# A change to a kernel

A Trainium2 kernel in Tile. Each change is traced through the code before it is run; then its result is given, and at the end why.

## The inputs

From the reference program:

~~~python
D_MODEL = 1024
BATCH = 1
SEQ = 256
DEPTH = 1
CTX_LEN = 256
GRID_W = 64
EPS = 1e-6
ATT_HEADS = 8
ATT_KV_HEADS = 2
ATT_GROUP = ATT_HEADS // ATT_KV_HEADS
HEAD_DIM = 64
WINDOW = 128
ATT_BLOCK = 128
ROPE_BASE = 10000.0
AXIS_ROT = HEAD_DIM // 2
GLA_HEADS = 4
GLA_DK = 64
GLA_DV = 128
GLA_RANK = 16
GLA_TAU = 16.0
GLA_CHUNK = 64
N_EXPERTS = 32
TOP_K = 4
D_FF = D_MODEL
SWIGLU_ALPHA = 1.702
SWIGLU_LIMIT = 7.0
MOE_BLOCK = 256
ATT_W = ATT_HEADS * HEAD_DIM
ATT_KV_W = ATT_KV_HEADS * HEAD_DIM
GLA_K_W = GLA_HEADS * GLA_DK
GLA_V_W = GLA_HEADS * GLA_DV
IN_SPLITS = (ATT_W, ATT_KV_W, ATT_KV_W, GLA_K_W, GLA_K_W, GLA_V_W, GLA_V_W, GLA_RANK, GLA_RANK, D_MODEL, D_MODEL)
C_IN = sum(IN_SPLITS)
kernel_name = 'hybrid_swa_gla_moe_dit_layer'
_drawn_inputs = setup_inputs
def setup_inputs(seed: int = 0) -> dict:
    key = jax.random.key(seed)
    ks = jax.random.split(key, 26)
    D = D_MODEL
    def nrm(k, shape, scale):
        return jax.random.normal(k, shape, jnp.float32) * scale
    return {
        'x': nrm(ks[0], (BATCH, SEQ, D), 1.0),
        'c': nrm(ks[1], (BATCH, D), 1.0),
        'ctx': nrm(ks[2], (BATCH, CTX_LEN, D), 1.0),
        'c_ctx': nrm(ks[3], (D,), 1.0),
        'w_mod': nrm(ks[4], (DEPTH, D, 6 * D), 0.5 * D ** -0.5),
        'b_mod': nrm(ks[5], (DEPTH, 6 * D), 0.02),
        'norm1': 1.0 + nrm(ks[6], (DEPTH, D), 0.02),
        'norm2': 1.0 + nrm(ks[7], (DEPTH, D), 0.02),
        'w_in': nrm(ks[8], (DEPTH, D, C_IN), D ** -0.5),
        'q_norm': 1.0 + nrm(ks[9], (DEPTH, HEAD_DIM), 0.02),
        'k_norm': 1.0 + nrm(ks[10], (DEPTH, HEAD_DIM), 0.02),
        'attn_sink': nrm(ks[11], (DEPTH, ATT_HEADS), 0.5),
        'w_alpha_f': nrm(ks[12], (DEPTH, GLA_RANK, GLA_K_W), GLA_RANK ** -0.5),
        'b_alpha_f': nrm(ks[13], (DEPTH, GLA_K_W), 0.1),
        'w_alpha_b': nrm(ks[14], (DEPTH, GLA_RANK, GLA_K_W), GLA_RANK ** -0.5),
        'b_alpha_b': nrm(ks[15], (DEPTH, GLA_K_W), 0.1),
        'gla_norm': 1.0 + nrm(ks[16], (DEPTH, GLA_DV), 0.02),
        'w_branch_attn': nrm(ks[17], (DEPTH, ATT_W, D), ATT_W ** -0.5),
        'w_branch_gla': nrm(ks[18], (DEPTH, GLA_V_W, D), GLA_V_W ** -0.5),
        'w_out': nrm(ks[19], (DEPTH, D, D), D ** -0.5),
        'w_router': nrm(ks[20], (DEPTH, D, N_EXPERTS), D ** -0.5),
        'b_router': nrm(ks[21], (DEPTH, N_EXPERTS), 0.01),
        'w_exp_in': nrm(ks[22], (DEPTH, N_EXPERTS, D, 2 * D_FF), D ** -0.5),
        'b_exp_in': nrm(ks[23], (DEPTH, N_EXPERTS, 2 * D_FF), 0.02),
        'w_exp_out': nrm(ks[24], (DEPTH, N_EXPERTS, D_FF, D), D_FF ** -0.5),
        'b_exp_out': nrm(ks[25], (DEPTH, N_EXPERTS, D), 0.02),
    }
def setup_inputs(seed=0):
    import zlib
    import numpy as np
    out = dict(_drawn_inputs(seed))
    spreads = {}
    factors = {'norm1': 5.628,
     'norm2': 14.253,
     'q_norm': 8.0,
     'k_norm': 8.0,
     'attn_sink': 8.0,
     'w_alpha_f': 3.387,
     'b_alpha_f': 7.138,
     'w_alpha_b': 2.835,
     'b_alpha_b': 6.562,
     'gla_norm': 8.0,
     'b_router': 50.217,
     'b_exp_in': 31.187,
     'b_exp_out': 64.0}
    for name, (base, spread) in spreads.items():
        noise = np.random.default_rng([zlib.crc32(name.encode()), seed]).standard_normal(out[name].shape)
        drawn = base * np.exp(spread * noise) if base else spread * noise
        out[name] = jnp.asarray(drawn.astype(out[name].dtype))
    for name, factor in factors.items():
        out[name] = (out[name] * factor).astype(out[name].dtype)
    return out
~~~

## The kernel

This version passes the check below. Parts that the changes do not touch are left out, as marked.

~~~python
import numpy as np
import concourse.bass as bass
import concourse.tile as tile
from concourse import mybir
from concourse.bass import ds
F32 = mybir.dt.float32
F32R = mybir.dt.float32r
BF16 = mybir.dt.bfloat16
U8 = mybir.dt.uint8
U32 = mybir.dt.uint32
I32 = mybir.dt.int32
AF = mybir.ActivationFunctionType
ALU = mybir.AluOpType
AX = mybir.AxisListType
PSUM = bass.MemoryType.PSUM
DRAM = bass.MemoryType.DRAM
P = 128
D = 1024
KB = D // P
NE = 32
CAP = 64
EPS = 1e-6
LV = (64, 32, 16, 8, 4, 2, 1)
NLV = len(LV)
NLC = 2 * NLV + 1
def _shape_constants():
# ... lines 27 to 36 left out
    iot = np.tile(np.arange(32, dtype=f), (P, 1))
    slot = np.tile(np.arange(1, CAP + 1, dtype=f), (P, 1))
# ... lines 39 to 44 left out
    qf, kf, qb, kb = [], [], [], []
# ... lines 46 to 57 left out
    oth = [tt > ii, tt < ii, np.ones((P, P), bool)]
# ... lines 59 to 62 left out
def layer(tc, t, dbg=None):
# ... lines 64 to 67 left out
    def dump(name, ap):
        if dbg and name in dbg:
            sp.dma_start(dbg[name], ap)
    cst = es.enter_context(tc.tile_pool(name="cst", bufs=1))
    dram = es.enter_context(tc.tile_pool(name="dram", bufs=1, space=DRAM))
    wp = es.enter_context(tc.tile_pool(name="wp", bufs=2))
    NRAW = 4
    split_pool = [None]
    def raw_load(src, name):
        r = wp.tile(list(src.shape), F32, tag="raw", name=name, bufs=NRAW)
        sp.dma_start(r, src)
        return r
    def split(r, name, lo_eng=None):
        h = split_pool[0].tile(list(r.shape), F32R, tag="wh", name=name + "h")
        l = split_pool[0].tile(list(r.shape), F32R, tag="wl", name=name + "l")
        act.activation(h, r, AF.Copy)
        (lo_eng or dve).tensor_sub(l, r, h.bitcast(F32))
        return h, l
    def kchunks(w, c0, n, name):
        out = []
        for q in range(w.shape[0] // 512):
            out.append(raw_load(w[q * 512:(q + 1) * 512, c0:c0 + n].rearrange("(k p) n -> p k n", p=P), f"{name}{q}"))
        return out
    cf = cst.tile([P, 544], F32, name="cf")
    cb = cst.tile([P, 640], BF16, name="cb")
# ... lines 93 to 98 left out
    ones = cst.tile([P, P], F32, name="ones")
    dve.memset(ones, 1.0)
    half = cst.tile([P, 32], F32, name="half")
    dve.memset(half, -0.5)
    def rstd(out, ss, n, tmp):
        dve.tensor_scalar(tmp, ss, 1.0 / n, EPS, op0=ALU.mult, op1=ALU.add)
        pool.tensor_tensor(out, tmp, half[:, 0:out.shape[1]], op=ALU.pow)
    mid, sub = ExitStack(), ExitStack()
    bx = mid.enter_context(tc.tile_pool(name="bx", bufs=1))
    split_pool[0] = mid.enter_context(tc.tile_pool(name="spl", bufs=2))
    mx = sub.enter_context(tc.tile_pool(name="mx", bufs=1, side="right"))
    v2n = [0]
    def v2(shape, name, dt=F32):
        v2n[0] += 1
        return mx.tile(shape, dt, tag="v2", name=f"{name}_{v2n[0]}", bufs=8)
    pj = mid.enter_context(tc.tile_pool(name="pj", bufs=4, space=PSUM))
    ms = mid.enter_context(tc.tile_pool(name="ms", bufs=4, space=PSUM))
    def bank(pool_=None, tag="ms", name="b"):
        return (pool_ or ms).tile([P, 512], F32, tag=tag, name=name)
    sm = mx.tile([P, P], F32, name="sm")
# ... lines 119 to 122 left out
    off, at = {}, 0
# ... lines 124 to 128 left out
    for i in range(4):
        src = t["x"][0] if i < 2 else t["ctx"][0]
        xi = mx.tile([P, D], F32, tag="u4", name=f"xin{i}", bufs=2)
        act.dma_start(xi, src[(i % 2) * P:(i % 2 + 1) * P])
        xt.append(xi)
    cbs = mx.tile([P, 640], F32, tag="sq", name="cbs")
# ... lines 135 to 140 left out
    smT = mx.tile([P, at], F32, name="smT")
    dve.tensor_copy(smT, smp[:, 0:at])
    cs = mx.tile([P, 16], F32, name="cs")
# ... lines 144 to 146 left out
    c4 = mx.tile([P, KB, 4], F32R, name="c4")
# ... lines 148 to 150 left out
    ss = mx.tile([P, 4], F32, name="ss")
    rx = mx.tile([P, 4], F32, name="rx")
    tx = mx.tile([P, 4], F32, name="tx")
    xnT = bx.tile([P, KB, 512], F32, tag="t1", name="xnT")
    for i in range(4):
        sq = mx.tile([P, D], F32, tag="sq", name=f"sq{i}")
# ... lines 157 to 178 left out
    m4 = bx.tile([4, 2 * D], F32, tag="acc", name="m4")
# ... lines 180 to 182 left out
    s4 = mx.tile([4, 2], F32, name="s4")
    act.dma_start(s4, t["s4"])
    mtp = bank(name="mtp")
    for n in range(16):
        pe.matmul(mtp[:, 2 * n:2 * n + 2], m4[:, n * P:(n + 1) * P], s4, start=True, stop=True)
    md = mx.tile([P, 16, 2], F32, name="md")
    ob = off["bm"]
    dve.tensor_tensor(md, mtp[:, 0:32].rearrange("p (n s) -> p n s", s=2),
                      smT[:, ob:ob + 16].unsqueeze(2).to_broadcast([P, 16, 2]), op=ALU.add)
    on = off["n1"]
    dve.scalar_tensor_tensor(md[:, 8:16], md[:, 8:16], 1.0,
                             smT[:, on:on + 8].unsqueeze(2).to_broadcast([P, 8, 2]), op0=ALU.add, op1=ALU.mult)
    hh = bx.tile([P, KB, 512], F32R, tag="hh", name="hh")
    hl = bx.tile([P, KB, 512], F32R, tag="hl", name="hl")
    win = t["w_in"][0]
    for k in range(KB):
        hk = v2([P, 512], "hk")
        for s in range(2):
            dve.tensor_scalar(hk[:, s * 256:(s + 1) * 256], xnT[:, k, s * 256:(s + 1) * 256],
                              md[:, 8 + k, s:s + 1], md[:, k, s:s + 1], op0=ALU.mult, op1=ALU.add)
        act.activation(hh[:, k], hk, AF.Copy)
        dve.tensor_sub(hl[:, k], hk, hh[:, k].bitcast(F32))
    mrow = dram.tile([1, 4 * D], F32, name="mrow")
    bml = t["b_mod"]
    def late_mod(half_):
        name = f"ml{half_}"
        acc = bx.tile([P, 2 * D], F32, tag="acc", name=name)
        c0 = 2 * D * (1 + half_)
        for k in range(KB):
            r = raw_load(wmod[k * P:(k + 1) * P, c0:c0 + 2 * D], f"{name}{k}")
            if k == 0:
                act.activation(acc, r, AF.Copy, scale=csv[:, k, 0:1])
            else:
                act.activation(r, r, AF.Copy, scale=csv[:, k, 0:1])
                pool.tensor_add(acc, acc, r)
            yield
        brow = raw_load(bml[:, c0:c0 + 2 * D], name + "b")
        for n in range(4):
            b = bank(pj, "pj", f"{name}p{n}")
            pe.matmul(b[0:1], ones[:, 0:1], acc[:, n * 512:(n + 1) * 512], start=True, stop=True)
            dve.tensor_add(brow[:, n * 512:(n + 1) * 512], b[0:1], brow[:, n * 512:(n + 1) * 512])
        act.dma_start(mrow[:, c0 - 2 * D:c0], brow)
        yield
    from itertools import chain
    late = chain(late_mod(0), late_mod(1))
    def late_step(n=1):
        for _ in range(n):
            next(late, None)
    def proj(c0, n, tiles, ctx_n, name, evac):
        ch = kchunks(win, c0, n, name)
        bs = [bank(pj, "pj", f"{name}_{i}") for i in tiles]
        for q, r in enumerate(ch):
            for kk in range(4):
                k = 4 * q + kk
                if kk % 2 == 0:
                    h, l = split(r[:, kk:kk + 2], f"{name}{k}")
                for a, w, last in ((hh, h, False), (hh, l, False), (hl, h, True)):
                    for i, b in zip(tiles, bs):
                        m = n if i < 2 else ctx_n
                        pe.matmul(b[:, 0:m], a[:, k, i * P:(i + 1) * P], w[:, kk % 2, 0:m],
                                  start=k == 0 and a is hh and w is h, stop=k == KB - 1 and last)
        for i, b in zip(tiles, bs):
            evac(i, b)
    gk = mx.tile([P, 4, 256], F32, tag="gk", name="gk")
    gv = mx.tile([P, 4, 512], F32, name="gv")
    gq = mx.tile([P, 2, 256], F32, tag="gq", name="gq")
    akv = mx.tile([P, 4, 256], F32, name="akv")
    aq = mx.tile([P, 2, 512], F32, tag="u4", name="aq", bufs=2)
    sgr = mx.tile([P, 2, 512], F32, tag="sq", name="sgr")
    def silu(i, c0, src):
        d = sgr[:, i, c0:c0 + 256]
        act.activation(d, src, AF.Tanh, scale=0.5)
        dve.scalar_tensor_tensor(d, d, 1.0, src, op0=ALU.add, op1=ALU.mult)
    def ev1(i, b):
        act.activation(gk[:, i], b[:, 0:256], AF.Copy)
        dve.tensor_copy(gv[:, i, 0:256], b[:, 256:512])
    def ev2(i, b):
        dve.tensor_copy(gv[:, i, 256:512], b[:, 0:256])
        if i < 2:
            silu(i, 0, b[:, 256:512])
    def ev3(i, b):
        dve.tensor_copy(akv[:, i], b[:, 0:256])
        if i < 2:
            act.activation(gq[:, i], b[:, 256:512], AF.Copy)
    def ev4(i, b):
        act.activation(aq[:, i], b, AF.Copy)
    def ev5(i, b):
        silu(i, 256, b[:, 0:256])
    wlr = mx.tile([P, KB, 32], F32, name="wlr")
    act.dma_start(wlr, win[:, 2304:2336].rearrange("(k p) n -> p k n", p=P))
    wlh = mx.tile([P, 2, KB, 32], F32R, name="wlh")
    pool.tensor_copy(wlh[:, 0], wlr)
    pool.tensor_sub(wlh[:, 1], wlr, wlh[:, 0].bitcast(F32))
    wal = mx.tile([33, 512], F32, name="wal")
    dve.memset(wal, 0.0)
# ... lines 278 to 280 left out
    act.dma_start(wal[32:33, 256:512], t["b_alpha_b"])
    proj(1024, 512, (0, 1, 2, 3), 512, "pa", ev1)
    lrp = bank(name="lrp")
    for k in range(KB):
        for x, (w, a) in enumerate(((0, hh), (0, hl), (1, hh))):
            pe.matmul(lrp[0:32], wlh[:, w, k], a[:, k], start=k == 0 and x == 0, stop=k == KB - 1 and x == 2)
    lrT = mx.tile([33, 512], F32, name="lrT")
    dve.memset(lrT[32:33], 1.0)
    act.activation(lrT[0:32], lrp[0:32], AF.Copy)
    clr = bx.tile([P, 33 * P], F32R, tag="lsg", name="clr")
    cls = [raw_load(t["cl"][:, a:min(a + 2048, 33 * P)], f"cl{a}") for a in range(0, 33 * P, 2048)]
    for j, r in enumerate(cls):
        act.activation(clr[:, j * 2048:j * 2048 + r.shape[1]], r, AF.Copy)
    cmk = mx.tile([P, NLV, P], U8, name="cmk")
    cms = raw_load(t["cm"], "cms")
    pool.tensor_copy(cmk, cms.rearrange("p (l n) -> p l n", l=NLV))
    las = bx.tile([P, 2, 4, 512], F32R, tag="t1", name="las")
    for i in range(4):
        zp = bank(name=f"zp{i}")
        pe.matmul(zp, lrT[:, i * P:(i + 1) * P], wal, start=True, stop=True)
        za = v2([P, 512], "za")
        dve.tensor_scalar(za, zp, -1.0, None, op0=ALU.mult)
        dve.tensor_tensor(za, za, zp, op=ALU.min)
        act.activation(za, za, AF.Exp)
        act.activation(za, za, AF.Ln, bias=1.0)
        dve.scalar_tensor_tensor(za, zp, 0.0, za, op0=ALU.min, op1=ALU.subtract)
        act.activation(las[:, 0, i], za, AF.Copy)
        dve.tensor_sub(las[:, 1, i], za, las[:, 0, i].bitcast(F32))
    proj(1536, 512, (0, 1, 2, 3), 256, "pc", ev2)
    late_step(2)
    proj(512, 512, (0, 1, 2, 3), 256, "pb", ev3)
    late_step(2)
    proj(0, 512, (0, 1), 0, "pe", ev4)
    late_step(2)
    lc = lambda d, j, n=1: clr[:, (d * NLC + j) * P:(d * NLC + j + n) * P]
    oth = lambda j: clr[:, (2 * NLC + j) * P:(2 * NLC + j + 1) * P]
    st = {}
    for d in range(2):
        seqs = (2, 3) if d == 0 else (3, 2)
        sp_ = [bank(name=f"st{d}{f}") for f in range(2)]
        lat_i = 0 if d == 0 else 1
        ke = {}
        for i, later in ((seqs[0], seqs[1]), (seqs[1], None), (lat_i, None)):
            eb = bank(name=f"ke{d}{i}")
            mm = [(oth(d), i)] + ([(oth(2), later)] if later is not None else [])
            for x, (cm_, ti) in enumerate(mm):
                for hl_ in range(2):
                    pe.matmul(eb[:, 0:256], cm_, las[:, hl_, ti, d * 256:(d + 1) * 256],
                              start=x == 0 and hl_ == 0, stop=x == len(mm) - 1 and hl_ == 1)
            kf = v2([P, 256], "kf")
            act.activation(kf, eb[:, 0:256], AF.Exp)
            dve.tensor_mul(kf, kf, gk[:, i])
            ke[i] = kf
            for f in range(2):
                pe.matmul(sp_[f][:, 0:256] if i >= 2 else sp_[f][:, 256:512], kf[:, f * P:(f + 1) * P],
                          gv[:, i, f * 256:(f + 1) * 256], start=i == seqs[0] or i < 2, stop=i != seqs[0],
                          skip_group_check=True)
        for f in range(2):
            s = mx.tile([P, 2, 2, P], F32, name=f"S{d}{f}")
            pool.memset(s, 0.0)
            for hd in range(2):
                dve.tensor_copy(s[hd * 64:hd * 64 + 64, :, hd],
                                sp_[f][hd * 64:hd * 64 + 64].rearrange("p (a h n) -> p a h n", a=2, h=2)[:, :, hd])
            st[d, f] = s
    qk, A, qfs = {}, {}, {}
    for i in range(2):
        qkp = bank(name=f"qkp{i}")
        for f in range(2):
            pe.transpose(qkp[:, 2 * f * P:(2 * f + 1) * P], gq[:, i, f * P:(f + 1) * P], ident)
            pe.transpose(qkp[:, (2 * f + 1) * P:(2 * f + 2) * P], gk[:, i, f * P:(f + 1) * P], ident)
        qk[i] = mx.tile([P, 2, 2, P], F32, name=f"qkT{i}")
        qv = qkp.rearrange("p (f w n) -> p f w n", f=2, w=2)
        act.activation(qk[i][:, :, 0], qv[:, :, 0], AF.Copy, scale=0.125)
        dve.tensor_copy(qk[i][:, :, 1], qv[:, :, 1])
    proj(2048, 256, (0, 1), 0, "pd", ev5)
    late_step(1)
    gn = mx.tile([P, P], F32, name="gn")
    act.dma_start(gn, t["gla_norm"].to_broadcast([P, P]))
    dve.tensor_scalar(gn, gn, 0.5, None, op0=ALU.mult)
    dve.tensor_mul(sgr.rearrange("p i (h n) -> p (i h) n", h=4), sgr.rearrange("p i (h n) -> p (i h) n", h=4),
                   gn.unsqueeze(1).to_broadcast([P, 8, P]))
    brT = bx.tile([P, 4, 4, 256], F32R, tag="t1", name="brT")
    og = mx.tile([P, 2, 512], F32, tag="u4", name="og", bufs=2)
    gs = mx.tile([P, 2, 4], F32, name="gs")
    gr_ = mx.tile([P, 2, 4], F32, name="gr_")
    def to_branch(src, i, which):
        b = bank(name=f"tb{which}{i}")
        for k in range(4):
            pe.transpose(b[:, k * P:(k + 1) * P], src[:, k * P:(k + 1) * P], ident)
        bv = b.rearrange("p (k n) -> p k n", k=4)
        h = brT[:, 2 * which, :, i * P:(i + 1) * P]
        act.activation(h, bv, AF.Copy)
        dve.tensor_tensor(brT[:, 2 * which + 1, :, i * P:(i + 1) * P], bv, h.bitcast(F32), op=ALU.subtract)
    def gla_units():
        for i in range(2):
            A[i] = mx.tile([P, 2, 2, P], F32, name=f"A{i}")
            la = lambda d, hl_, f, i=i: las[:, hl_, i, d * 256 + f * P:d * 256 + (f + 1) * P]
            for g in range(4):
                n = 2 if g < 3 else 1
                Es = []
                for f in range(2):
                    qkf = qk[i][:, f]
                    eb = bank(name=f"e{i}{f}{g}")
                    for x in range(4):
                        pe.matmul(eb[:, 0:2 * n * P], la(x // 2, x % 2, f), lc(x // 2, 4 * g, 2 * n), start=x == 0, stop=x == 3)
                    if g == 3:
                        for x in range(4):
                            pe.matmul(eb[:, (2 + x // 2) * P:(3 + x // 2) * P], la(x // 2, x % 2, f), lc(x // 2, 14),
                                      start=x % 2 == 0, stop=x % 2 == 1)
                    E = v2([P, 2, 2, P], f"E{i}{f}{g}")
                    act.activation(E, eb.rearrange("p (l w n) -> p l w n", l=2, w=2), AF.Exp)
                    if g < 3:
                        dve.tensor_mul(E, E, qkf.unsqueeze(1).to_broadcast([P, 2, 2, P]))
                    else:
                        s = st[i, f]
                        col = E[:, 1, 0, P - 1:P] if i == 0 else E[:, 1, 1, 0:1]
                        dve.scalar_tensor_tensor(s[:, 1], s[:, 0], col, s[:, 1], op0=ALU.mult, op1=ALU.add)
                        qf = mx.tile([P, 2, P], F32, name=f"qf{i}{f}")
                        dve.tensor_mul(qf, E[:, 1], qkf[:, 0].unsqueeze(1).to_broadcast([P, 2, P]))
                        qfs[i, f] = qf
                        dve.tensor_mul(E[:, 0], E[:, 0], qkf)
                        dve.tensor_scalar(E[:, 1, 0], qkf[:, 0], 2.0, None, op0=ALU.mult)
                        dve.tensor_copy(E[:, 1, 1], qkf[:, 1])
                    Es.append(E)
                for hd in range(2):
                    lo = hd * 64
                    ab = bank(name=f"a{i}{g}{hd}")
                    for j in range(2):
                        for f in range(2):
                            pe.matmul(ab[:, (2 * j + f) * P:(2 * j + f + 1) * P], Es[f][lo:lo + 64, j, 1],
                                      Es[f][lo:lo + 64, j, 0], start=True, stop=True)
                    for j in range(2):
                        src = ab[:, j * 256:(j + 1) * 256].rearrange("p (f n) -> p f n", f=2)
                        if g + j == 0:
                            act.activation(A[i][:, hd], src, AF.Copy)
                        else:
                            dve.copy_predicated(A[i][:, hd], cmk[:, 2 * g + j - 1].unsqueeze(1).to_broadcast([P, 2, P]), src)
                yield
        for i in range(2):
            ob_ = bank(name=f"og{i}")
            for hd in range(4):
                f, h2_ = hd // 2, hd % 2
                o = ob_[:, hd * P:(hd + 1) * P]
                pe.matmul(o, A[i][:, h2_, f], gv[:, i, hd * P:(hd + 1) * P], start=True, stop=False)
                pe.matmul(o, qfs[i, f][:, 0], st[0, f][:, 0 if i == 0 else 1, h2_], start=False, stop=False)
                pe.matmul(o, qfs[i, f][:, 1], st[1, f][:, 1 if i == 0 else 0, h2_], start=False, stop=True)
            sq = v2([P, 512], f"gsq{i}")
            act.activation(sq, ob_, AF.Square)
            dve.tensor_reduce(gs[:, i], sq.rearrange("p (h n) -> p h n", h=4), axis=AX.X, op=ALU.add)
            dve.tensor_scalar(gs[:, i], gs[:, i], 1.0 / 128, EPS, op0=ALU.mult, op1=ALU.add)
            pool.tensor_tensor(gr_[:, i], gs[:, i], half[:, 0:4], op=ALU.pow)
            dve.tensor_tensor(og[:, i].rearrange("p (h n) -> p h n", h=4), ob_.rearrange("p (h n) -> p h n", h=4),
                              gr_[:, i].unsqueeze(2).to_broadcast([P, 4, P]), op=ALU.mult)
            dve.tensor_mul(og[:, i], og[:, i], sgr[:, i])
            to_branch(og[:, i], i, 1)
            yield
    qn = mx.tile([P, 2, 64], F32, name="qn")
    act.dma_start(qn[:, 0], t["q_norm"].to_broadcast([P, 64]))
    act.dma_start(qn[:, 1], t["k_norm"].to_broadcast([P, 64]))
    snk = mx.tile([P, 8], F32, name="snk")
    act.dma_start(snk, t["attn_sink"].to_broadcast([P, 8]))
    tab = mx.tile([P, 2, 2, 2, 64], F32, name="tab")
    for w in range(2):
        g = qn[:, w]
        gsw = qn[:, w].rearrange("p (a h n) -> p a h n", a=2, h=2)
        dve.tensor_mul(tab[:, w, 0], rc.rearrange("p (i n) -> p i n", i=2), g.unsqueeze(1).to_broadcast([P, 2, 64]))
        for h_ in range(2):
            for i in range(2):
# ... lines 449 to 451 left out
    def rope(dst, src, w, i, nh):
        c_, s_ = tab[:, w, 0, i], tab[:, w, 1, i]
        tmp = v2([P, nh, 64], "rt")
        sv = src.rearrange("p h (a f n) -> p h a f n", a=2, f=2)
        tv = tmp.rearrange("p h (a f n) -> p h a f n", a=2, f=2)
        sw = s_.rearrange("p (a f n) -> p a f n", a=2, f=2)
        for f in range(2):
            dve.tensor_tensor(tv[:, :, :, f], sv[:, :, :, 1 - f],
                              sw[:, :, f].unsqueeze(1).to_broadcast([P, nh, 2, 16]), op=ALU.mult)
        dve.tensor_mul(dst, src, c_.unsqueeze(1).to_broadcast([P, nh, 64]))
        dve.tensor_add(dst, dst, tmp)
    qs = mx.tile([P, 2, 8], F32, name="qs")
    ks = mx.tile([P, 4, 2], F32, name="ks")
    kr = v2([P, 4, 2, 64], "kr")
    qT = mx.tile([P, 4, 2, P], F32, tag="gk", name="qT")
    kT = mx.tile([P, 512], F32, tag="gq", name="kT")
    sq = v2([P, 4, 2, 64], "ksq")
    kv_ = akv[:, :, 0:128].rearrange("p i (h n) -> p i h n", h=2)
    dve.tensor_mul(sq, kv_, kv_)
    dve.tensor_reduce(ks, sq, axis=AX.X, op=ALU.add)
    dve.tensor_scalar(ks, ks, 1.0 / 64, EPS, op0=ALU.mult, op1=ALU.add)
    pool.tensor_tensor(ks.rearrange("p a b -> p (a b)"), ks.rearrange("p a b -> p (a b)"), half[:, 0:8], op=ALU.pow)
    dve.tensor_mul(kr, kv_, ks.unsqueeze(3).to_broadcast([P, 4, 2, 64]))
    kp = bank(name="kp")
    for i in range(4):
        kd = mx.tile([P, 2, 64], F32, tag="kd", name=f"kd{i}", bufs=2)
        if i < 2:
            rope(kd, kr[:, i], 1, i, 2)
        else:
            dve.tensor_mul(kd, kr[:, i], qn[:, 1].unsqueeze(1).to_broadcast([P, 2, 64]))
        pe.transpose(kp[:, i * P:(i + 1) * P], kd.rearrange("p h n -> p (h n)"), ident)
    act.activation(kT, kp, AF.Copy)
    for i in range(2):
        sq = v2([P, 512], f"qsq{i}")
        dve.tensor_mul(sq, aq[:, i], aq[:, i])
        dve.tensor_reduce(qs[:, i], sq.rearrange("p (h n) -> p h n", h=8), axis=AX.X, op=ALU.add)
        dve.tensor_scalar(qs[:, i], qs[:, i], 1.0 / 64, EPS, op0=ALU.mult, op1=ALU.add)
        pool.tensor_tensor(qs[:, i], qs[:, i], half[:, 0:8], op=ALU.pow)
        qr = v2([P, 4, 2, 64], f"qr{i}")
        dve.tensor_tensor(qr.rearrange("p g v n -> p v g n"), aq[:, i].rearrange("p (v g n) -> p v g n", v=2, g=4),
                          qs[:, i].rearrange("p (v g) -> p v g", v=2).unsqueeze(3).to_broadcast([P, 2, 4, 64]), op=ALU.mult)
        qd = v2([P, 8, 64], f"qd{i}")
        rope(qd, qr.rearrange("p g v n -> p (g v) n"), 0, i, 8)
        qp = bank(name=f"qp{i}")
        for g in range(4):
            pe.transpose(qp[:, g * P:(g + 1) * P], qd.rearrange("p h n -> p (h n)")[:, g * P:(g + 1) * P], ident)
        act.activation(qT[:, :, i], qp.rearrange("p (g n) -> p g n", g=4), AF.Copy)
    ao = mx.tile([P, 2, 512], F32, tag="u4", name="ao", bufs=2)
    nsk = mx.tile([P, 8], F32, name="nsk")
    snp = mx.tile([P, 8], F32, name="snp")
    dve.tensor_copy(snp.rearrange("p (g v) -> p v g", v=2), snk.rearrange("p (v g) -> p v g", v=2))
    dve.tensor_scalar(nsk, snp, -1.0, None, op0=ALU.mult)
    def attn_units():
        for i in range(2):
            oc = slice(P, 2 * P) if i == 0 else slice(0, P)
            for g in range(4):
                nm = f"{i}{g}"
                st4 = mx.tile([P, 4, 2], F32, tag="st4", name=f"st4{nm}", bufs=3)
                nmx, den, esk = st4[:, 0], st4[:, 1], st4[:, 2]
                sb = [bank(name=f"s{nm}{v}") for v in range(2)]
                for v in range(2):
                    pe.matmul(sb[v], qT[v * 64:v * 64 + 64, g, i], kT[v * 64:v * 64 + 64], start=True, stop=False,
                              skip_group_check=True)
                for v in range(2):
                    pe.matmul(sb[v][:, oc], identb, far_a if i == 0 else far_b, start=False, stop=True, skip_group_check=True)
                for v in range(2):
                    dve.tensor_reduce(nmx[:, v:v + 1], sb[v], axis=AX.X, op=ALU.max, negate=True)
                dve.scalar_tensor_tensor(nmx, nmx, 0.125, nsk[:, 2 * g:2 * g + 2], op0=ALU.mult, op1=ALU.min)
                dve.tensor_add(esk, nmx, snp[:, 2 * g:2 * g + 2])
                Pm = []
                for v in range(2):
                    p_ = v2([P, 512], f"Pm{nm}{v}")
                    act.activation(p_, sb[v], AF.Exp, bias=nmx[:, v:v + 1], scale=0.125, accum_out=den[:, v:v + 1])
                    Pm.append(p_)
                act.activation(esk, esk, AF.Exp)
                dve.tensor_add(den, den, esk)
                dve.reciprocal(den, den)
                PTs = []
                for v in range(2):
                    pb = bank(name=f"pt{nm}{v}")
                    for b4 in range(4):
                        pe.transpose(pb[:, b4 * P:(b4 + 1) * P], Pm[v][:, b4 * P:(b4 + 1) * P], ident)
                    PT = v2([P, 4, P], f"PT{nm}{v}")
                    pv = pb.rearrange("p (b n) -> p b n", b=4)
                    (act.activation(PT, pv, AF.Copy) if v else dve.tensor_copy(PT, pv))
                    PTs.append(PT)
                ob_ = bank(name=f"o{nm}")
                for v in range(2):
                    for b4 in range(4):
                        pe.matmul(ob_[:, v * 64:(v + 1) * 64], PTs[v][:, b4], akv[:, b4, P + v * 64:P + (v + 1) * 64],
                                  start=b4 == 0, stop=b4 == 3)
                dve.tensor_tensor(ao[:, i].rearrange("p (v g n) -> p g v n", v=2, g=4)[:, g],
                                  ob_[:, 0:P].rearrange("p (v n) -> p v n", v=2),
                                  den.unsqueeze(2).to_broadcast([P, 2, 64]), op=ALU.mult)
                yield
            to_branch(ao[:, i], i, 0)
    ga_, at_ = gla_units(), attn_units()
    done = [False, False]
    while not all(done):
        for j, (u, n) in enumerate(((ga_, 1), (at_, 1))):
            for _ in range(n):
                if not done[j] and next(u, u) is u:
                    done[j] = True
    sg = bx.tile([P, 2, 2 * D], F32, tag="lsg", name="sg")
    for n in range(4):
        def ev(i, b, n=n):
            act.activation(sg[:, i, n * 512:(n + 1) * 512], b, AF.Tanh, scale=0.5)
        proj(2336 + n * 512, 512, (0, 1), 0, f"pg{n}", ev)
        late_step(2)
    late_step(20)
    dump("og", og.rearrange("p i n -> p (i n)"))
    dump("ao", ao.rearrange("p i n -> p (i n)"))
    sub.close()
    keep = es.enter_context(tc.tile_pool(name="keep", bufs=1, side="right"))
    xn = keep.tile([P, 2, D], F32, name="xn")
    tl = ExitStack()
    mx = tl.enter_context(tc.tile_pool(name="tl", bufs=1, side="right"))
    def mm3(bs, ah, al, ks_, r, first, last, name):
        for kk, k in enumerate(ks_):
            if kk % 2 == 0:
                h, l = split(r[:, kk:kk + 2], f"{name}{k}")
            for a, ww, x in ((ah, h, 0), (ah, l, 1), (al, h, 2)):
                for i, b in enumerate(bs):
                    pe.matmul(b, a[:, k, i * P:(i + 1) * P], ww[:, kk % 2], start=first and kk == 0 and x == 0,
                              stop=last and kk == len(ks_) - 1 and x == 2)
    yb = mx.tile([P, 2, D], F32, name="yb")
    for n in range(2):
        for which, w in ((0, t["w_branch_attn"][0]), (1, t["w_branch_gla"][0])):
            r = kchunks(w, n * 512, 512, f"wb{n}{which}")
            bs = [bank(pj, "pj", f"br{n}{which}{i}") for i in range(2)]
            mm3(bs, brT[:, 2 * which], brT[:, 2 * which + 1], range(4), r[0], True, True, f"wb{n}{which}")
            for i in range(2):
                g = sg[:, i, which * D + n * 512:which * D + (n + 1) * 512]
                dst = yb[:, i, n * 512:(n + 1) * 512]
                if which == 0:
                    dve.scalar_tensor_tensor(dst, g, 1.0, bs[i], op0=ALU.add, op1=ALU.mult)
                else:
                    dve.scalar_tensor_tensor(g, g, 1.0, bs[i], op0=ALU.add, op1=ALU.mult)
                    dve.tensor_add(dst, dst, g)
    yh = bx.tile([P, KB, 256], F32R, tag="hh", name="yh")
    yl = bx.tile([P, KB, 256], F32R, tag="hl", name="yl")
# ... lines 593 to 604 left out
    gt = mx.tile([P, 3, D], F32, name="gt")
    act.dma_start(gt, mrow[:, 0:3 * D].rearrange("o (a n) -> o a n", a=3).to_broadcast([P, 3, D]))
    for i in range(2):
        act.dma_start(xn[:, i], t["x"][0][i * P:(i + 1) * P])
    for n in range(2):
# ... lines 610 to 613 left out
        for i in range(2):
            sl = slice(n * 512, (n + 1) * 512)
            tmp = mx.tile([P, 512], F32, tag="xt", name=f"xt{n}{i}", bufs=2)
# ... lines 617 to 619 left out
    h2h = keep.tile([P, 2, D], F32R, name="h2h")
    h2l = keep.tile([P, 2, D], F32R, name="h2l")
    wr = mx.tile([P, KB, NE], F32, name="wr")
    act.dma_start(wr, t["w_router"][0].rearrange("(k p) n -> p k n", p=P))
    br = mx.tile([P, NE], F32, name="br")
    act.dma_start(br, t["b_router"].to_broadcast([P, NE]))
    n2 = mx.tile([P, D], F32, name="n2")
    act.dma_start(n2, t["norm2"].to_broadcast([P, D]))
    dve.scalar_tensor_tensor(n2, gt[:, 2], 1.0, n2, op0=ALU.add, op1=ALU.mult)
    wd = keep.tile([P, 2, NE], F32, name="wd")
    selb = mx.tile([P, 2, NE], BF16, name="selb")
    sel = mx.tile([P, 2, NE], F32, name="sel")
    s2 = mx.tile([P, 2], F32, name="s2")
    r2 = mx.tile([P, 2], F32, name="r2")
    t2 = mx.tile([P, 2], F32, name="t2")
    for i in range(2):
        h2 = mx.tile([P, D], F32, tag="h2", name=f"h2{i}", bufs=2)
# ... lines 637 to 643 left out
        hT = mx.tile([P, KB, P], F32, tag="hT", name=f"hT{i}", bufs=2)
        for g in range(2):
# ... lines 646 to 649 left out
            bv = b.rearrange("p (k n) -> p k n", k=4)
            (act.activation(dst, bv, AF.Copy) if g else dve.tensor_copy(dst, bv))
        for k in range(KB):
            pe.matmul(lp[:, 0:NE], hT[:, k], wr[:, k], start=k == 0, stop=k == KB - 1)
        lg = mx.tile([P, NE], F32, tag="lg", name=f"lg{i}", bufs=2)
        dve.tensor_add(lg, lp[:, 0:NE], br)
        m8 = mx.tile([P, 8], F32, tag="m8", name=f"m8{i}", bufs=2)
        i8 = mx.tile([P, 8], U32, tag="i8", name=f"i8{i}", bufs=2)
        if8 = mx.tile([P, 8], F32, tag="if8", name=f"if8{i}", bufs=2)
# ... lines 659 to 661 left out
        ng = mx.tile([P, 1], F32, tag="ng", name=f"ng{i}", bufs=2)
        dve.tensor_scalar(ng, m8[:, 0:1], -1.0, None, op0=ALU.mult)
        e4 = mx.tile([P, 4], F32, tag="e4", name=f"e4{i}", bufs=2)
        dn = mx.tile([P, 1], F32, tag="dn", name=f"dn{i}", bufs=2)
        act.activation(e4, m8[:, 0:4], AF.Exp, bias=ng, accum_out=dn)
        dve.reciprocal(dn, dn)
        dve.tensor_scalar(e4, e4, dn, None, op0=ALU.mult)
        eq = mx.tile([P, 4, NE], F32, tag="eq", name=f"eq{i}", bufs=2)
        dve.tensor_tensor(eq, iot.unsqueeze(1).to_broadcast([P, 4, NE]), if8[:, 0:4].unsqueeze(2).to_broadcast([P, 4, NE]),
                          op=ALU.is_equal)
        dve.tensor_reduce(sel[:, i], eq.rearrange("p k e -> p e k"), axis=AX.X, op=ALU.add)
        dve.tensor_copy(selb[:, i], sel[:, i])
        dve.tensor_mul(eq, eq, e4.unsqueeze(2).to_broadcast([P, 4, NE]))
        dve.tensor_reduce(wd[:, i], eq.rearrange("p k e -> p e k"), axis=AX.X, op=ALU.add)
    pos = keep.tile([P, 2, NE], F32, name="pos")
    pp = bank(name="pp")
# ... lines 678 to 683 left out
    cnt = keep.tile([P, 1], F32, name="cnt")
    dve.tensor_reduce(cnt, pp[:, 2 * NE:3 * NE], axis=AX.X, op=ALU.max)
    cnti = keep.tile([P, 1], I32, name="cnti")
    dve.tensor_copy(cnti, cnt)
    wdr = keep.tile([P, 2, NE, 2], F32R, name="wdr")
    dve.tensor_copy(wdr[:, :, :, 0], wd)
    dve.tensor_sub(wdr[:, :, :, 1], wd, wdr[:, :, :, 0].bitcast(F32))
    wdT = keep.tile([NE, 2, P], F32, name="wdT")
# ... lines 692 to 703 left out
    mp = mo.enter_context(tc.tile_pool(name="mp", bufs=1))
    split_pool[0] = mo.enter_context(tc.tile_pool(name="spl2", bufs=2))
    yp = mo.enter_context(tc.tile_pool(name="yp", bufs=1, space=PSUM))
    gp = mo.enter_context(tc.tile_pool(name="gp", bufs=2, space=PSUM))
    mi = mo.enter_context(tc.tile_pool(name="mi", bufs=2, space=PSUM))
    b2 = mp.tile([NE, D], F32, name="b2")
    act.dma_start(b2, t["b_exp_out"][0])
    b1T = keep.tile([P, NE, 16], F32, name="b1T")
    b1r = t["b_exp_in"][0].rearrange("e (b p) -> (e b) p", p=P)
    b1p = bank(mi, "mi", "b1p")
    for j in range(4):
        bt = mp.tile([P, P], F32, tag="b1", name=f"b1{j}", bufs=2)
# ... lines 716 to 718 left out
    identr = mp.tile([P, P], F32R, name="identr")
    act.activation(identr, ident, AF.Copy)
    gt2 = keep.tile([P, D], F32, name="gt2")
# ... lines 722 to 727 left out
    GC = (0, D, 512, D + 512)
    GS = 4
    def group_hot(g):
        G = mp.tile([P, 2, GS, 2, CAP], F32R, tag="G", name=f"G{g}", bufs=2)
        for hf in range(2):
            dve.tensor_tensor(G[:, :, :, hf], slot1.unsqueeze(1).unsqueeze(1).to_broadcast([P, 2, GS, CAP]),
                              pos[:, :, g * GS:(g + 1) * GS].unsqueeze(3).to_broadcast([P, 2, GS, CAP]), op=ALU.is_equal)
        xs = mp.tile([P, GS, KB, 2 * CAP], F32R, tag="xs", name=f"xs{g}", bufs=2)
        return G, xs
    def gather(G, xs, k):
        b = bank(mi, "mi", "ga")
        for hf, src in enumerate((h2h, h2l)):
            for i in range(2):
                pe.matmul(b[:, hf * 256:(hf + 1) * 256], src[:, i, k * P:(k + 1) * P], G[:, i, :, 0],
                          start=i == 0, stop=i == 1)
        dst = xs[:, :, k].rearrange("p e (h s) -> p h e s", h=2)
        bv = b.rearrange("p (h e s) -> p h e s", h=2, e=GS)
        (act.activation(dst, bv, AF.Copy) if k % 2 else dve.tensor_copy(dst, bv))
    class Ex:
        pass
    def start(e, G):
# ... lines 749 to 756 left out
        x.st = mp.tile([P, 256], F32R, tag="st", name=f"st{e}", bufs=3)
        act.activation(x.st, b[:, 0:256], AF.Copy)
        x.w = mp.tile([P, 1], F32, tag="ws", name=f"ws{e}", bufs=3)
        dve.tensor_reduce(x.w, b[:, 256:258], axis=AX.X, op=ALU.add)
        x.a = mp.tile([P, KB, 2 * CAP], F32R, tag="a", name=f"a{e}", bufs=2)
        return x
    def load1(e, g):
        return kchunks(w1[e], GC[g], 512, f"w1_{e}_{g}_")
    def load2(e, n):
        return kchunks(w2[e], n * 512, 512, f"w2_{e}_{n}_")
    def big(chunks, lhs, name):
        b = bank(gp, "gu", name)
        for q, r in enumerate(chunks):
            h, l = split(r, f"{name}_{q}")
            for kk in range(4):
                k = 4 * q + kk
                pe.matmul(b, lhs[:, k], h[:, kk], start=k == 0, stop=False)
                pe.matmul(b, lhs[:, k], l[:, kk], start=False, stop=k == KB - 1)
        return b
    def layer1(x, xs, g, ch):
        b = big(ch, xs[:, x.e % GS], f"g{x.e}_{g}")
        gu = mp.tile([P, 512], F32, tag="gu", name=f"gu{x.e}_{g}", bufs=3)
        act.activation(gu, b, AF.Copy)
        return gu
    def fold(x, g, gu):
        b = mi.tile([P, 256], F32, tag="mi", name=f"t{x.e}_{g}")
# ... lines 783 to 785 left out
        o = mp.tile([P, 4, CAP], F32, tag="o1", name=f"o{x.e}_{g}", bufs=3)
        dve.tensor_tensor(o, b.rearrange("p (b s) -> p b s", b=4),
                          b1T[:, x.e, up * 8 + hf * 4:up * 8 + hf * 4 + 4].unsqueeze(2).to_broadcast([P, 4, CAP]), op=ALU.add)
        if not up:
            dve.tensor_scalar(o, o, 7.0, None, op0=ALU.min)
            sg_ = mp.tile([P, 4, CAP], F32, tag="sg", name=f"sg{x.e}_{g}", bufs=2)
# ... lines 792 to 800 left out
    def layer2(x, n, ch):
        b = big(ch, x.a, f"d{x.e}_{n}")
        oh = mp.tile([P, 512], F32R, tag="oh", name=f"oh{x.e}_{n}", bufs=2)
        ol = mp.tile([P, 512], F32R, tag="ol", name=f"ol{x.e}_{n}", bufs=2)
        act.activation(oh, b, AF.Copy, scale=x.w)
        dve.scalar_tensor_tensor(ol, b, x.w, oh.bitcast(F32), op0=ALU.mult, op1=ALU.subtract)
        return oh, ol
    def scatter(x, n, o):
        for i in range(2):
            for q in range(2):
                pe.matmul(ys[i][n], x.st[:, i * P:(i + 1) * P], o[q], start=False,
                          stop=x.e == NE - 1 and q == 1, skip_group_check=True)
# ... lines 813 to 852 left out
    for i in range(2):
        for n in range(2):
            sl = slice(n * 512, (n + 1) * 512)
            tmp = mp.tile([P, 512], F32, tag="gu", name=f"f{i}{n}", bufs=3)
# ... lines 857 to 861 left out
    with tc.If(most > CAP):
        fb = ExitStack()
        fp = fb.enter_context(tc.tile_pool(name="fp", bufs=1))
        fq = fb.enter_context(tc.tile_pool(name="fq", bufs=2, space=PSUM))
        wm = fp.tile([P, 2, NE], F32, name="wm")
        dve.scalar_tensor_tensor(wm, pos, float(CAP), wd, op0=ALU.is_gt, op1=ALU.mult)
        hT = fp.tile([P, KB, 2 * P], F32, name="fhT")
        for i in range(2):
            h2 = fp.tile([P, D], F32, tag="fh2", name=f"fh2{i}")
            dve.tensor_add(h2, h2h[:, i].bitcast(F32), h2l[:, i].bitcast(F32))
            for k in range(KB):
                b = fq.tile([P, 512], F32, tag="fb", name=f"fb{i}{k}")
                pe.transpose(b[:, 0:P], h2[:, k * P:(k + 1) * P], ident)
                dve.tensor_copy(hT[:, k, i * P:(i + 1) * P], b[:, 0:P])
        yf = fp.tile([P, 2, D], F32, name="yf")
        dve.memset(yf, 0.0)
        with tc.For_i(0, NE, 1) as e:
            be = fp.tile([P, 16], F32, name="be")
            dve.tensor_copy(be, b1T[:, ds(e, 1)].rearrange("p o b -> p (o b)"))
            we = fp.tile([P, 2], F32, name="we")
            dve.tensor_copy(we, wm[:, :, ds(e, 1)].rearrange("p i o -> p (i o)"))
            aT = fp.tile([P, KB, 2 * P], F32, name="faT")
            for hf in range(2):
                ws = []
                for g in range(2):
                    for q in range(2):
                        w = fp.tile([P, 4, 512], F32, tag=f"fw{g}{q}", name=f"fw{g}{q}")
# ... lines 889 to 892 left out
                for b4 in range(4):
                    bs = [fq.tile([P, 512], F32, tag="fb", name=f"fg{g}") for g in range(2)]
# ... lines 895 to 899 left out
                    gt_ = fp.tile([P, 256], F32, tag="fgt", name="fgt")
                    up_ = fp.tile([P, 256], F32, tag="fup", name="fup")
                    sg_ = fp.tile([P, 256], F32, tag="fsg", name="fsg")
# ... lines 903 to 908 left out
            for n in range(2):
                ws = []
                for q in range(2):
                    w = fp.tile([P, 4, 512], F32, tag=f"fw0{q}", name=f"fv{q}")
# ... lines 913 to 915 left out
                for i in range(2):
                    b = fq.tile([P, 512], F32, tag="fb", name="fo")
# ... lines 918 to 927 left out
_INS = ['x', 'c', 'ctx', 'c_ctx', 'w_mod', 'b_mod', 'norm1', 'norm2', 'w_in', 'q_norm', 'k_norm', 'attn_sink',
        'w_alpha_f', 'b_alpha_f', 'w_alpha_b', 'b_alpha_b', 'gla_norm', 'w_branch_attn', 'w_branch_gla', 'w_out',
        'w_router', 'b_router', 'w_exp_in', 'b_exp_in', 'w_exp_out', 'b_exp_out']
def _consts():
    c = _shape_constants()
    c["s4"] = np.tile(np.eye(2, dtype=np.float32), (2, 1))
    return c
def kernel(**inputs):
# ... lines 936 to 943 left out
    for name, a in arrays.items():
        t[name[3:]] = nc.dram_tensor(name, a.shape, mybir.dt.from_np(a.dtype), kind="ExternalInput").ap()
    t["out"] = nc.dram_tensor("out_x", (1, 256, D), F32, kind="ExternalOutput").ap()
# ... lines 947 to 951 left out
~~~

## The check

Each version is built for the chip and then run in the instruction-level simulator with its race detector on. The run must end, and the outputs must be finite and agree with the reference within bounds. A version can fail by a data race, a semaphore race, a deadlock, NaN or inf, wrong values, a read of memory that it has not written, or a refusal by the build. The simulator fills memory that was never written with NaN and refuses most reads of bytes that still belong to an earlier tile. Tile gives a tile its slot at its first write; tiles of one tag take their slots in the order in which the code first writes them, while other ready work may be reordered; a deadlock over slots is found when the kernel is built.

## Change 1, to the kernel above

~~~diff
--- before.py
+++ after.py
@@ -306,42 +306,13 @@
         dve.scalar_tensor_tensor(za, zp, 0.0, za, op0=ALU.min, op1=ALU.subtract)
         act.activation(las[:, 0, i], za, AF.Copy)
         dve.tensor_sub(las[:, 1, i], za, las[:, 0, i].bitcast(F32))
-    proj(1536, 512, (0, 1, 2, 3), 256, "pc", ev2)
-    late_step(2)
     proj(512, 512, (0, 1, 2, 3), 256, "pb", ev3)
     late_step(2)
     proj(0, 512, (0, 1), 0, "pe", ev4)
     late_step(2)
     lc = lambda d, j, n=1: clr[:, (d * NLC + j) * P:(d * NLC + j + n) * P]
     oth = lambda j: clr[:, (2 * NLC + j) * P:(2 * NLC + j + 1) * P]
-    st = {}
-    for d in range(2):
-        seqs = (2, 3) if d == 0 else (3, 2)
-        sp_ = [bank(name=f"st{d}{f}") for f in range(2)]
-        lat_i = 0 if d == 0 else 1
-        ke = {}
-        for i, later in ((seqs[0], seqs[1]), (seqs[1], None), (lat_i, None)):
-            eb = bank(name=f"ke{d}{i}")
-            mm = [(oth(d), i)] + ([(oth(2), later)] if later is not None else [])
-            for x, (cm_, ti) in enumerate(mm):
-                for hl_ in range(2):
-                    pe.matmul(eb[:, 0:256], cm_, las[:, hl_, ti, d * 256:(d + 1) * 256],
-                              start=x == 0 and hl_ == 0, stop=x == len(mm) - 1 and hl_ == 1)
-            kf = v2([P, 256], "kf")
-            act.activation(kf, eb[:, 0:256], AF.Exp)
-            dve.tensor_mul(kf, kf, gk[:, i])
-            ke[i] = kf
-            for f in range(2):
-                pe.matmul(sp_[f][:, 0:256] if i >= 2 else sp_[f][:, 256:512], kf[:, f * P:(f + 1) * P],
-                          gv[:, i, f * 256:(f + 1) * 256], start=i == seqs[0] or i < 2, stop=i != seqs[0],
-                          skip_group_check=True)
-        for f in range(2):
-            s = mx.tile([P, 2, 2, P], F32, name=f"S{d}{f}")
-            pool.memset(s, 0.0)
-            for hd in range(2):
-                dve.tensor_copy(s[hd * 64:hd * 64 + 64, :, hd],
-                                sp_[f][hd * 64:hd * 64 + 64].rearrange("p (a h n) -> p a h n", a=2, h=2)[:, :, hd])
-            st[d, f] = s
+    dec = mx.tile([P, 4], F32, name="dec")
     qk, A, qfs = {}, {}, {}
     for i in range(2):
         qkp = bank(name=f"qkp{i}")
@@ -352,13 +323,6 @@
         qv = qkp.rearrange("p (f w n) -> p f w n", f=2, w=2)
         act.activation(qk[i][:, :, 0], qv[:, :, 0], AF.Copy, scale=0.125)
         dve.tensor_copy(qk[i][:, :, 1], qv[:, :, 1])
-    proj(2048, 256, (0, 1), 0, "pd", ev5)
-    late_step(1)
-    gn = mx.tile([P, P], F32, name="gn")
-    act.dma_start(gn, t["gla_norm"].to_broadcast([P, P]))
-    dve.tensor_scalar(gn, gn, 0.5, None, op0=ALU.mult)
-    dve.tensor_mul(sgr.rearrange("p i (h n) -> p (i h) n", h=4), sgr.rearrange("p i (h n) -> p (i h) n", h=4),
-                   gn.unsqueeze(1).to_broadcast([P, 8, P]))
     brT = bx.tile([P, 4, 4, 256], F32R, tag="t1", name="brT")
     og = mx.tile([P, 2, 512], F32, tag="u4", name="og", bufs=2)
     gs = mx.tile([P, 2, 4], F32, name="gs")
@@ -392,9 +356,8 @@
                     if g < 3:
                         dve.tensor_mul(E, E, qkf.unsqueeze(1).to_broadcast([P, 2, 2, P]))
                     else:
-                        s = st[i, f]
-                        col = E[:, 1, 0, P - 1:P] if i == 0 else E[:, 1, 1, 0:1]
-                        dve.scalar_tensor_tensor(s[:, 1], s[:, 0], col, s[:, 1], op0=ALU.mult, op1=ALU.add)
+                        dve.tensor_copy(dec[:, 2 * i + f:2 * i + f + 1],
+                                        E[:, 1, 0, P - 1:P] if i == 0 else E[:, 1, 1, 0:1])
                         qf = mx.tile([P, 2, P], F32, name=f"qf{i}{f}")
                         dve.tensor_mul(qf, E[:, 1], qkf[:, 0].unsqueeze(1).to_broadcast([P, 2, P]))
                         qfs[i, f] = qf
@@ -416,6 +379,7 @@
                         else:
                             dve.copy_predicated(A[i][:, hd], cmk[:, 2 * g + j - 1].unsqueeze(1).to_broadcast([P, 2, P]), src)
                 yield
+    def out_units():
         for i in range(2):
             ob_ = bank(name=f"og{i}")
             for hd in range(4):
@@ -544,14 +508,51 @@
                                   ob_[:, 0:P].rearrange("p (v n) -> p v n", v=2),
                                   den.unsqueeze(2).to_broadcast([P, 2, 64]), op=ALU.mult)
                 yield
-            to_branch(ao[:, i], i, 0)
     ga_, at_ = gla_units(), attn_units()
-    done = [False, False]
-    while not all(done):
-        for j, (u, n) in enumerate(((ga_, 1), (at_, 1))):
-            for _ in range(n):
-                if not done[j] and next(u, u) is u:
-                    done[j] = True
+    for u in "EEFEEFEEFEEFFFFFF":
+        next(ga_ if u == "E" else at_, None)
+    proj(1536, 512, (0, 1, 2, 3), 256, "pc", ev2)
+    late_step(2)
+    proj(2048, 256, (0, 1), 0, "pd", ev5)
+    late_step(1)
+    gn = mx.tile([P, P], F32, name="gn")
+    act.dma_start(gn, t["gla_norm"].to_broadcast([P, P]))
+    dve.tensor_scalar(gn, gn, 0.5, None, op0=ALU.mult)
+    dve.tensor_mul(sgr.rearrange("p i (h n) -> p (i h) n", h=4), sgr.rearrange("p i (h n) -> p (i h) n", h=4),
+                   gn.unsqueeze(1).to_broadcast([P, 8, P]))
+    st = {}
+    for d in range(2):
+        seqs = (2, 3) if d == 0 else (3, 2)
+        sp_ = [bank(name=f"st{d}{f}") for f in range(2)]
+        lat_i = 0 if d == 0 else 1
+        ke = {}
+        for i, later in ((seqs[0], seqs[1]), (seqs[1], None), (lat_i, None)):
+            eb = bank(name=f"ke{d}{i}")
+            mm = [(oth(d), i)] + ([(oth(2), later)] if later is not None else [])
+            for x, (cm_, ti) in enumerate(mm):
+                for hl_ in range(2):
+                    pe.matmul(eb[:, 0:256], cm_, las[:, hl_, ti, d * 256:(d + 1) * 256],
+                              start=x == 0 and hl_ == 0, stop=x == len(mm) - 1 and hl_ == 1)
+            kf = v2([P, 256], "kf")
+            act.activation(kf, eb[:, 0:256], AF.Exp)
+            dve.tensor_mul(kf, kf, gk[:, i])
+            ke[i] = kf
+            for f in range(2):
+                pe.matmul(sp_[f][:, 0:256] if i >= 2 else sp_[f][:, 256:512], kf[:, f * P:(f + 1) * P],
+                          gv[:, i, f * 256:(f + 1) * 256], start=i == seqs[0] or i < 2, stop=i != seqs[0],
+                          skip_group_check=True)
+        for f in range(2):
+            s = mx.tile([P, 2, 2, P], F32, name=f"S{d}{f}")
+            pool.memset(s, 0.0)
+            for hd in range(2):
+                dve.tensor_copy(s[hd * 64:hd * 64 + 64, :, hd],
+                                sp_[f][hd * 64:hd * 64 + 64].rearrange("p (a h n) -> p a h n", a=2, h=2)[:, :, hd])
+            dve.scalar_tensor_tensor(s[:, 1], s[:, 0], dec[:, 2 * d + f:2 * d + f + 1], s[:, 1], op0=ALU.mult, op1=ALU.add)
+            st[d, f] = s
+    for i in range(2):
+        to_branch(ao[:, i], i, 0)
+    for _ in out_units():
+        pass
     sg = bx.tile([P, 2, 2 * D], F32, tag="lsg", name="sg")
     for n in range(4):
         def ev(i, b, n=n):
~~~

### Trace

1. The diff, hunk by hunk.
   - Hunk 1: `proj(1536, …, "pc", ev2)` and `late_step(2)` leave their place, as does the whole `st` loop (`ms` banks `st..` and `ke..`, `v2` tiles `kf`, reads of `las`, `clr`, `gk`, `gv`). `dec`, `[P, 4]` F32, is added in `mx`.
   - Hunk 2: `proj "pd"`, `gn` and the scaling of `sgr` leave their place.
   - Hunk 3: the in-place update of `s[:, 1]` becomes `tensor_copy` into one column of `dec`.
   - Hunk 4: the second half of `gla_units` becomes the generator `out_units`.
   - Hunk 5: `to_branch(ao…)` leaves `attn_units`. The driver loop becomes the string `"EEFEEFEEFEEFFFFFF"`. After it come `pc`, `pd`, `gn`, the `st` loop with the update through `dec`, `to_branch(ao)` and `out_units`.

2. `dec`. Who writes it before its read? In `gla_units` at g = 3, for i = 0, 1 and f = 0, 1, the column `2 * i + f` takes `E[:, 1, 0, P - 1:P]` or `E[:, 1, 1, 0:1]`. That copy stands before `dve.tensor_scalar(E[:, 1, 0], …)` and `dve.tensor_copy(E[:, 1, 1], …)` overwrite the source. The read is `dec[:, 2 * d + f:2 * d + f + 1]`, a `[P, 1]` F32 scalar in SBUF, for `st[d, f]`. The old code indexed `st[i, f]` with the same factor, so d = i gives the same arithmetic. All four columns are written if the E units run to i = 1, g = 3.

3. The driver string. It is four times `EEF`, then five more `F`: 8 E and 9 F. `gla_units` yields once per (i, g): 2 × 4 = 8, so the eighth `next` completes i = 1, g = 3. `attn_units` yields 8 times and the ninth call ends it, with the default `None` taken. All units are traced.

4. Names and indices. `out_units` reads `st`, `qfs`, `A`, `og`, `sgr`; it runs after the `st` loop and after `gn`. `gv[:, i, 256:512]` is written by `ev2` in `pc`, now before the `st` loop and before `out_units`; attention does not read `gv`. `sgr` is written by `ev2` and `ev5`, then scaled, then read. Program order is right for all of these.

5. Shared tags, one at a time, because long moves extend lifetimes. `mx` and `bx` are pools with `bufs=1`.
   - `t1`: `xnT`, `las`, `brT`. The last reads of `las` are now in the `st` loop, and `brT` is first written by `to_branch(ao[:, 0], 0, 0)` after that loop. Closed.
   - `lsg`: `clr`, `sg`. `oth(d)` is read in the `st` loop; `sg` is first written later by `ev` of `pg0`. Closed.
   - `u4`, two slots: the `xin{i}` tiles, then `aq`, `ao`, `og`. `aq` is read last in the q loop; `ao` is written in attention and `og` in `out_units`, which takes the slot that `aq` left. Closed.
   - `sq`: `cbs` and the `sq{i}` tiles precede `sgr`; nothing with this tag follows it in `mx`. Closed.
   - `gq`: `gq` is read last by the transposes into `qkp`; `kT` is written later. Closed.

6. The tag `gk`. The tiles are
   `gk = mx.tile([P, 4, 256], F32, tag="gk", name="gk")` and
   `qT = mx.tile([P, 4, 2, P], F32, tag="gk", name="qT")`.
   Neither line gives `bufs`, so one slot of 4 × 256 × 4 = 4096 bytes per partition serves both. `qT` has 4 × 2 × 128 × 4 = 4096 bytes. `qT` can take the slot only once every access to `gk` is done.
   Before the change, the accesses to `gk` were `ev1`, the `st` loop's `dve.tensor_mul(kf, kf, gk[:, i])` and the transposes into `qkp`. All stood before `act.activation(qT[:, :, i], …)`.
   After the change, `tensor_mul(kf, kf, gk[:, i])` stands after the units, six times (d = 0: i = 2, 3, 0; d = 1: i = 3, 2, 1). The first write of `qT` stands before the units. The lifetime of `gk` therefore reaches past the first write of `qT`.

7. Could the scheduler resolve this by running the `st` loop early, ahead of `qT`? What must the six multiplies wait for?
   - Each needs `kf = v2([P, 256], "kf")`, a tile of tag `v2` with 8 slots, first written by `act.activation(kf, eb[:, 0:256], AF.Exp)`.
   - Tiles of one tag are first written in code order. Before the first `kf` in that order stand the attention tiles: per (i, g), two `Pm` and two `PT`, 8 × 4 = 32 tiles.
   - `Pm` is first written by `act.activation(p_, sb[v], AF.Exp, …)`, which reads `sb[v]`, which `pe.matmul(sb[v], qT[v * 64:v * 64 + 64, g, i], …)` produces.
   - That matmul reads `qT`, hence waits for the first write of `qT`.
   So the chain is: `qT` write → release of `gk` → `kf` multiply → slot for `kf` → first write of `Pm` → scores → `qT` write. It is closed.

8. The same by PSUM: `eb` and `sp_` come from `ms`, tag `ms`, 4 banks. In code order they follow `sb` for (0, 0), whose first write reads `qT`. The `ke` matmul cannot take its bank before `sb` was written and later passed on. This is a second closed path, independent of `v2`. Reordering of ready work does not open either one, since these are first writes within one tag.

9. Could `qT` instead take the slot while `gk` still has a later read, leaving stale bytes for that read? The release of a tile depends on all its accessors, the moved multiplies included. The slot is thus not handed over early, and the fault is a wait that never ends rather than a read of another tile's bytes.

10. Remaining places. `proj "pc"` and `"pd"` use `pj`, `wp` and `spl`, whose tiles take their slots in code order; `hh` and `hl` remain live until `yh`, `yl`. `to_branch` takes a fresh `ms` bank each time. `dec` holds 16 bytes per partition, and its slot is padded to 32. The left-out parts do not bear on the two `gk` lines.

11. Weighing. The arithmetic, `dec` and the order of the units hold. The moved reads of `gk` lie behind `qT`, which shares its single slot, and both the `v2` and the `ms` orders tie those reads behind the consumers of `qT`. The cycle holds on every schedule. Deadlocks over slots are found when the kernel is built, so the forecast is a deadlock before any number is computed.

Verdict before the run: it deadlocks (chance of passing: 3 in 100).

### Result

The version deadlocked.

~~~text
DeadlockException: Deadlock detected!
Tile qT_884 (needed by I-932, InstActivation from kernel.py::462) is waiting for a slot of tag 'gk' of pool 'mx' (bufs=1); all of that tag's slots are held by gk_402.
Tile sg_1933 (needed by I-2004, InstActivation from kernel.py::559) is waiting for a slot of tag 'lsg' of pool 'bx' (bufs=1); all of that tag's slots are held by clr_575.
Tile pg2_0_2109 (needed by I-2115, InstMatmult from kernel.py::242) is waiting for a slot of tag 'pj' of pool 'pj' (bufs=4); all of that tag's slots are held by pg0_0_1938, pg0_1_1939, pg1_0_2029, pg1_1_2030.
Tile pg24h_2143 (needed by I-2145, InstActivation from kernel.py::83) is waiting for a slot of tag 'wh' of pool 'spl' (bufs=2); all of that tag's slots are held by pg20h_2111, pg22h_2127.
Tile wb000_2297 (needed by I-2298, InstDMACopy from kernel.py::78) is waiting for a slot of tag 'raw' of pool 'wp' (bufs=4); all of that tag's slots are held by ml1b_2273, pg21_2107, pg30_2185, pg31_2187.
If the tiles on a line above must be live at the same time, raise bufs= for their tag or give some of them another tag.
  line 948, in kernel: with tile.TileContext(nc) as tc:
~~~

## Trying a fix

Step 6 found it: `qT_884`, needed by I-932 at line 462, waits on tag `gk` (`bufs=1`), held by `gk_402`; steps 7 and 8 close the loop. The other four lines follow from it. `qT` needs another slot; a `u4` slot is free then and costs no space.

~~~diff
--- before.py
+++ after.py
@@ -428,5 +428,5 @@
     ks = mx.tile([P, 4, 2], F32, name="ks")
     kr = v2([P, 4, 2, 64], "kr")
-    qT = mx.tile([P, 4, 2, P], F32, tag="gk", name="qT")
+    qT = mx.tile([P, 4, 2, P], F32, tag="u4", name="qT", bufs=2)
     kT = mx.tile([P, 512], F32, tag="gq", name="kT")
     sq = v2([P, 4, 2, 64], "ksq")
~~~

First writes of `u4` run `aq`, `qT`, `ao`, `og`. `aq` is read last in the q loop, before `ao`; `qT` is read last in attention, before `og`. Two slots therefore suffice, and `gk` stays alone in its own. All four tiles take 4096 bytes per partition, so the tag does not grow. The remaining risks are the 16 bytes of `dec`, likely covered, and a fault in the moved block that the deadlock hid. Chance of passing: 88 in 100.

The patched version passed the check.

The pass confirms that the shared slot was the fault and that the message's other lines needed no repair of their own; the patched version was not run on a chip. The patch cures the fault and keeps the whole change. `ao` now waits for the last read of `aq`, and `og` for that of `qT`; the order of the first writes in `ms` already put both after those reads. The try's list of first writes in `u4` leaves out the four `xin{i}` tiles, which come before `aq`. That the `u4` slot is free by then rests partly on left-out readers of `xin{i}`.

## Why change 1 failed

Two rules decide the case: tiles of one tag are first written in code order, and while every slot of the tag is held, the next tile gets one only once a holder has had its last use. In the original kernel the `st` loop stood before the first write of `qT`, so every read of `gk` could end without `qT`, and `qT` only had to wait for those reads.

On a chip. The build stops while the instructions are being ordered, so no program exists and nothing reaches a chip.

The trace in hindsight. The forecast of a deadlock was right. Step 6 decided it, and steps 7 and 8 showed that no reordering could open the cycle. The message settles step 9's doubt: the slot was not handed over early. Steps 2 to 4, on `dec`, the driver string and the program order, are borne out by the pass of the patched version, which keeps those lines. Step 5 closed `lsg` rightly, since that line of the message went away with the cycle. Its account of `u4` holds for the failing version; in the patched version `ao` follows `aq` and `og` follows `qT`.

To carry over. When a block is moved later, list every tile it still uses and check whether another tile that needs the same slot, in a tag with no slot to spare, is first written before the block's new place. If so, check whether anything the block waits for, through its data or through the order of first writes in its own tags, needs that other tile.
